# A change to a kernel

A Trainium2 kernel in raw Bass. Each change is traced through the code before it is run; then its result is given, and at the end why.

## The inputs

From the reference program:

~~~python
D_MODEL = 1024
BATCH = 1
SEQ = 128
DEPTH = 2
DEC_BATCH = 1
DEC_SEQ = 512
PAST_LEN = 128
GRID_W = 64
EPS = 1e-6
ROPE_THETA = 10000.0
CHUNK = 128
Q_BLOCK = 128
ATT_HEAD_DIM = 64
ATT_WIDTH = D_MODEL // 2
ATT_HEADS = ATT_WIDTH // ATT_HEAD_DIM
ATT_KV_HEADS = ATT_HEADS // 4
ATT_KV_WIDTH = ATT_KV_HEADS * ATT_HEAD_DIM
SSD_WIDTH = D_MODEL // 2
SSD_HEAD_DIM = 64
SSD_HEADS = SSD_WIDTH // SSD_HEAD_DIM
SSD_GROUPS = 2
SSD_STATE = 64
SSD_CONV = 5
SSD_XBC = SSD_WIDTH + 2 * SSD_GROUPS * SSD_STATE
L0_IN = ATT_WIDTH + 2 * ATT_KV_WIDTH + SSD_WIDTH + SSD_XBC + 2 * SSD_HEADS
RET_HEADS = 4
RET_QK_WIDTH = D_MODEL
RET_V_WIDTH = 2 * D_MODEL
RET_DK = RET_QK_WIDTH // RET_HEADS
RET_DV = RET_V_WIDTH // RET_HEADS
L1_IN = 2 * RET_QK_WIDTH + 2 * RET_V_WIDTH
D_FF = -(-8 * D_MODEL // (3 * 256)) * 256
kernel_name = "hybrid_ssd_gqa_retention_diffusion_step"
F32 = jnp.float32
~~~

The reference program's inputs, by name, type and shape:

~~~text
x_prompt: float32 [1, 128, 1024]
x_sample: float32 [1, 512, 1024]
c: float32 [1, 1024]
cache_k0: float32 [1, 128, 2, 64]
cache_v0: float32 [1, 128, 2, 64]
state_ssd0: float32 [1, 2, 8, 64, 64]
state_ret1: float32 [1, 2, 4, 256, 512]
c_ctx: float32 [1024]
l0_w_ada: float32 [1024, 6144]
l0_b_ada: float32 [6144]
l0_norm_mix: float32 [1024]
l0_norm_ffn: float32 [1024]
l0_w_in: float32 [1024, 2064]
l0_w_out: float32 [1024, 1024]
l0_q_gain: float32 [64]
l0_k_gain: float32 [64]
l0_conv_w: float32 [5, 768]
l0_conv_b: float32 [768]
l0_dt_bias: float32 [2, 8]
l0_a_log: float32 [2, 8]
l0_d_skip: float32 [8]
l0_ssd_gain: float32 [512]
l0_w_gate: float32 [1024, 2816]
l0_w_up: float32 [1024, 2816]
l0_w_down: float32 [2816, 1024]
l1_w_ada: float32 [1024, 6144]
l1_b_ada: float32 [6144]
l1_norm_mix: float32 [1024]
l1_norm_ffn: float32 [1024]
l1_w_in: float32 [1024, 6144]
l1_w_out: float32 [2048, 1024]
l1_decay: float32 [2, 4]
l1_ret_gain: float32 [2048]
l1_w_gate: float32 [1024, 2816]
l1_w_up: float32 [1024, 2816]
l1_w_down: float32 [2816, 1024]
final_norm: float32 [1024]
~~~

## The kernel

This version passes the check below. Parts that the changes do not touch are left out, as marked.

~~~python
import concourse.bass as bass
from concourse import mybir
from contextlib import ExitStack, contextmanager
P = 128
D = 1024
KT = D // P
N_CTX = 128
N_LAT = 512
N = N_CTX + N_LAT
TT = N // P
GRID_W = 64
LT = N_LAT // P
HALF = N // 2
PAST = 128
EPS = 1e-6
HD = 64
NH = 8
NKV = 2
ATT_W = NH * HD
KV_W = NKV * HD
QKV_W = ATT_W + 2 * KV_W
SSD_W = NH * HD
ST = SSD_W // P
XBC_T = ST + 2
TAPS = 5
PADDED = N + 8
RH = 4
DK = 256
DV = 512
VT = DV // P
STRIP = N_LAT + (LT - 1) * P
D_FF = 2816
FT = D_FF // P
CHUNKS = [(0, 8), (8, 8), (16, 6)]
W = 256
SLOT = KT * W
OFF_Z = QKV_W
OFF_X = OFF_Z + SSD_W
OFF_DT = OFF_X + XBC_T * P
DTS = 2 * NH
ATT_SCALE = HD ** -0.5
K_SCALE = DK ** -0.5
ADA_JOBS = 6 * D // W
NM, NF, FIN, COND, CONV_B, SSD_G, CONV_W = (0, 16), (8, 24), 32, 40, 56, 62, 66
N_ROWS = 96
SH, SC, GA = (0, 24), (8, 32), (16, 40)
class Line:
    def __init__(self, eng, own):
        self.e, self.last = eng, own
        self.made, self.took, self.turn, self.per = {}, {}, None, {}
    def value(self, name, n):
        return n if self.turn is None else n + self.turn * self.per.get(name, 0)
    def up(self, name, k=1):
        self.last = name
        return self.told(name, k)
    def told(self, name, k=1):
        self.made[name] = self.made.get(name, 0) + k
        return k
    def ended(self):
        return self.value(self.last, self.made[self.last])
    def next(self, name, k=1):
        self.took[name] = self.took.get(name, 0) + k
        return self.value(name, self.took[name])
    def due(self, name, behind):
        self.next(name)
        assert self.turn is None or self.took[name] > behind, name
        return self.took[name] > behind
    def now(self, name, behind=0):
        return self.value(name, self.took[name] - behind)
    def skip(self, name, k=1):
        self.took[name] = self.took.get(name, 0) + k
    @contextmanager
    def loop(self, turns, per):
        made, took = dict(self.made), dict(self.took)
        with self.e.Fori(0, turns) as i:
            self.turn, self.per = i, per
            yield i
        self.turn = None
        for now, was in ((self.made, made), (self.took, took)):
            for name in now:
                grown = now[name] - was.get(name, 0)
                assert grown in (0, per.get(name, 0)), (name, grown, per)
                now[name] += grown * (turns - 1)
SIGNALS = {
# ... lines 85 to 106 left out
    "a_ready cum_made cum_read": "log decays; their running sums made, copied",
    "xt_made xt_read bt_made bt_read cb_made cb_read": "x, B token-major and C.B, made and copied",
    "rows_made arg_ready diag_exp rows_read": "a head's sums along the tokens; the diagonal's exponents, exponentials; sums used",
    "m_ready y_made y_read": "a head's decayed C.B; its y made, copied",
    "wst_arg wst_exp bw_ready fs_made s_out_ready": "the steps of the prompt's final states",
    "aT_made aT_read y32_ready l0_mixed": "attention's output turned, read; y normed; all split",
    "silu_ready gu32_ready gu_hi gu_ready ffn_over": "SiLU(gate), its product with up, that one's parts; the FFN's buffers free",
    "head_used decay_exp arg1_ready strip_exp": "a head's small inputs used; decay rates, the strip's exponents and exponentials",
    "grow_ready grow_used wcol_ready": "decays along the tokens made, used; those of the prompt's keys",
    "qk_in rope_done v_in kp_made kw_ready": "q and k off the banks, rotated; v; the prompt's k turned, decayed",
    "score_made sc_ready y_part qg_ready state_done": "scores made, decayed, used; q decayed, times the cached state",
    "state_made fs_ready fs_out0 fs_out1": "a final state made, copied, in DRAM",
    "yr_read g_in z32_ready yg_hi yg_ready": "y copied; SiLU(g); their product and its parts",
    "final_ready out_T y_by_act y_by_dve": "half of the features normed; a piece turned, copied by ScalarE, by VectorE",
    "out": "a result is in DRAM",
}
class Floor:
    def __init__(self, nc):
        self.nc, self.at, self.top = nc, (nc.sbuf_base + 31) // 32 * 32, nc.sbuf_usable_end
    def __call__(self, name, shape, dt=mybir.dt.float32):
        size = 4
        for n in shape[1:]:
            size *= n
        t = self.nc.alloc_sbuf_tensor_at(name, shape, dt, offset=self.at)
        self.at += (size + 31) // 32 * 32
        assert self.at <= self.top, (name, self.at, self.top)
        return t
def trunk_kernel(nc, I, O):
    f32, f32r = mybir.dt.float32, mybir.dt.float32r
    ALU, ACT = mybir.AluOpType, mybir.ActivationFunctionType
    X = mybir.AxisListType.X
    ctx = ExitStack()
    with ctx:
# ... lines 140 to 142 left out
        h_hi, h_lo = sb("h_hi", [P, KT, N], f32r), sb("h_lo", [P, KT, N], f32r)
        h_end = sb.at
        raw = [sb(f"raw{s}", [P, SLOT]) for s in range(2)]
        w_hi = [sb(f"w_hi{s}", [P, SLOT], f32r) for s in range(2)]
        w_lo = [sb(f"w_lo{s}", [P, SLOT], f32r) for s in range(2)]
# ... lines 148 to 195 left out
        G_LEN = LT * (N_LAT + P)
# ... lines 197 to 220 left out
        v_tok = sb("v_tok", [P, TT, DV])
# ... lines 222 to 232 left out
        yR = qk
        sb.at = phase_at
        y_out = sb("y_out", [P, TT, D])
        acc = ctx.enter_context(nc.psum_tensor("acc", [P, 4, 512], f32))
        mix = ctx.enter_context(nc.psum_tensor("mix", [P, 4, 512], f32))
        accf, mixf = (t[:, :, :].rearrange("p a b -> p (a b)") for t in (acc, mix))
        ADA = mix[:, 3, 256:256 + 192].rearrange("p (l j c) -> p l j c", l=2, c=2)
        rB = mixf[:, 512:512 + N]
        ROWS = mix[0:4, 3, 0:W]
        S = {name: ctx.enter_context(nc.semaphore(name)) for names in SIGNALS for name in names.split()}
        block = ctx.enter_context(nc.Block())
        SEGS = [(0, slice(0, N_CTX), slice(0, N_CTX), 0),
                (0, slice(N_CTX, HALF), slice(N_CTX, HALF), 1),
                (1, slice(0, HALF), slice(HALF, N), 1)]
        PARTS = [(slice(0, N_CTX), 0), (slice(N_CTX, N), 1)]
        tok = lambda t: slice(t * P, (t + 1) * P)
        pad = lambda t: slice(0, P) if t == 0 else slice(4 + t * P, 4 + (t + 1) * P)
        LAT = slice(4 + P, 4 + P + N_LAT)
        pair = lambda r: acc[:, 2 * r:2 * r + 2, 0:HALF]
        halves = lambda t: t.rearrange("p (b n) -> p b n", b=2)
        units = [(t, h) for t in range(TT) for h in range(NH)]
        COPIER = ["y_by_act" if n < TT or n % 2 else "y_by_dve" for n in range(2 * TT)]
        copied = lambda n: COPIER[:n + 1].count(COPIER[n])
        @block.sync
        def _(eng):
            sp = Line(eng, "sp")
            job, ada = [0], [0]
            def kpn(w):
                return w.rearrange("(k p) n -> p k n", p=P)
            def load(dst, src, name):
                k = dst.shape[1]
                for a, b in ((0, k // 2), (k // 2, k)):
                    eng.dma_start(dst[:, a:b, :], src[:, a:b, :]).then_inc(S[name], sp.up(name, 16))
            def slot():
                s = job[0] % 2
                job[0] += 1
                if sp.due(f"w_lo{s}", 1):
                    eng.wait_ge(S[f"w_lo{s}"], sp.now(f"w_lo{s}", 1))
                return s
            def panel(src, cols=W):
                s = slot()
                k = src.shape[1]
                load(raw[s][:, 0:k * cols].rearrange("p (k n) -> p k n", n=cols), src, f"raw_in{s}")
            def gate_up(gate, up, f):
                s = slot()
                v = raw[s][:, :].rearrange("p (k n) -> p k n", n=W)
                for a, w in ((0, gate), (P, up)):
                    ins = eng.dma_start(v[:, :, a:a + P], kpn(w)[:, :, bass.ds(f, P)])
                    ins.then_inc(S[f"raw_in{s}"], sp.up(f"raw_in{s}", 16))
            def first_panel(n):
                dst = first_slots[n][:, :].rearrange("p (k n) -> p k n", n=W)
                load(dst, kpn(I["l0_w_ada"])[:, :, n * W:(n + 1) * W], f"first_in{n}")
            def ada_panel(w, n):
                s = ada[0] % 2
                ada[0] += 1
                if sp.due("ada_used", 2):
                    eng.wait_ge(S["ada_used"], sp.now("ada_used", 2))
                load(ada_raw[s][:, :].rearrange("p (k n) -> p k n", n=W), kpn(w)[:, :, bass.ds(n, W)], f"ada_in{s}")
# ... lines 291 to 306 left out
            def aside(dst, src, slow=False):
                eng.dma_start(dst, src, allow_slow_non_contiguous=slow).then_inc(S["l0_in"], sp.up("l0_in", 16))
# ... lines 309 to 328 left out
            for n in range(8, ADA_JOBS):
                s = n % 2
                if n < 10:
                    eng.wait_ge(S[f"w_lo{s}"], 4)
                else:
                    eng.wait_ge(S["ada_used"], n - 1)
# ... lines 335 to 358 left out
                    for j in range(4):
                        panel(kpn(down)[:, f0:f0 + nf, j * W:j * W + W])
            ffn(0)
            w_in, w_out = kpn(I["l1_w_in"]), I["l1_w_out"]
            per = {"raw_in0": 128, "raw_in1": 128, "w_lo0": 4, "w_lo1": 4}
            with sp.loop(RH, per) as h:
                panel(w_in[:, :, bass.ds(h * DK, W)])
                panel(w_in[:, :, bass.ds(h * DK + D, W)])
                for j in range(2):
                    panel(w_in[:, :, bass.ds(h * DV + j * W + 2 * D, W)])
                for j in range(2):
                    panel(w_in[:, :, bass.ds(h * DV + j * W + 4 * D, W)])
                for j in range(2):
                    panel(w_out.rearrange("(h k p) n -> p (h k) n", p=P, k=VT)[:, bass.ds(h * VT, VT), j * 2 * W:(j + 1) * 2 * W], 2 * W)
            ffn(1)
            for n in range(2 * TT):
                half, t = divmod(n, TT)
                eng.wait_ge(S[COPIER[n]], copied(n))
                cols = slice(half * 512, (half + 1) * 512)
                dst = O[0][0, :, cols] if t == 0 else O[1][0, (t - 1) * P:t * P, cols]
                eng.dma_start(dst, y_out[:, t, cols]).then_inc(S["out"], sp.up("out", 16))
            eng.wait_ge(S[sp.last], sp.ended())
            for b in range(2):
                eng.wait_ge(S[f"fs_out{b}"], 32 * RH)
        @block.tensor
        def _(eng):
# ... lines 385 to 387 left out
            def next_tile():
                r = tile[0] % 2
                tile[0] += 1
                if pe.due(f"acc_free{r}", 1):
                    eng.wait_ge(S[f"acc_free{r}"], pe.now(f"acc_free{r}", 1))
                return r
            def next_job():
                s = job[0] % 2
                job[0] += 1
                eng.wait_ge(S[f"w_lo{s}"], pe.next(f"w_lo{s}"))
                return s
            def tile_a(s, xh, xl, kts, col, cols=W, came=None, h_from=None):
                r = next_tile()
                for k in range(kts):
                    if came:
                        eng.wait_ge(S[came], pe.next(came))
                    if h_from is not None:
                        eng.wait_ge(S["h_ready"], h_from + k + 1)
                    for n, (w, x) in enumerate(((w_hi[s], xh), (w_hi[s], xl), (w_lo[s], xh))):
                        for b in range(2):
                            last = mm(acc[:, 2 * r + b, 0:HALF], w[:, k * cols + col:k * cols + col + P],
                                      x[:, k, b * HALF:(b + 1) * HALF],
                                      start=(k == 0 and n == 0), stop=(k == kts - 1 and n == 2))
                last.then_inc(S[f"acc_ready{r}"], pe.up(f"acc_ready{r}"))
            def first_pair(s):
                r = [next_tile() for _ in range(2)]
                for k in range(KT):
                    eng.wait_ge(S["h_ready"], pe.next("h_ready"))
                    for c in range(2):
                        for n, (w, x) in enumerate(((w_hi[s], h_hi), (w_hi[s], h_lo), (w_lo[s], h_hi))):
                            for b in range(2):
                                last = mm(acc[:, 2 * r[c] + b, 0:HALF], w[:, k * W + c * P:k * W + (c + 1) * P],
                                          x[:, k, b * HALF:(b + 1) * HALF],
                                          start=(k == 0 and n == 0), stop=(k == KT - 1 and n == 2))
                        if k == KT - 1:
                            last.then_inc(S[f"acc_ready{r[c]}"], pe.up(f"acc_ready{r[c]}"))
            def tile_b(s, t, came=None):
                r = next_tile()
                for k in range(KT):
                    if came:
                        eng.wait_ge(S[came], pe.next(came))
                    for n, (x, w) in enumerate(((h_hi, w_hi[s]), (h_hi, w_lo[s]), (h_lo, w_hi[s]))):
                        last = mm(acc[:, 2 * r, 0:W], x[:, k, tok(t)], w[:, k * W:(k + 1) * W],
                                  start=(k == 0 and n == 0), stop=(k == KT - 1 and n == 2))
                last.then_inc(S[f"acc_ready{r}"], pe.up(f"acc_ready{r}"))
            def ada_turn(l, n, rows=2):
                eng.wait_ge(S["row_in"], pe.next("row_in"))
                for c in range(2):
                    last = mm(ADA[:, l, bass.ds(n * 2 + c, 1), :].rearrange("p o c -> p (o c)"),
                              ada_row[0:rows, c * P:(c + 1) * P], ident[0:2, 0:2] if rows == 2 else fold[:, :], start=True, stop=True)
                last.then_inc(S["ada_turned"], pe.up("ada_turned"))
# ... lines 439 to 455 left out
            def split_ada_job(l, n, turn_rows):
                ada_turn(l, n - 1, turn_rows)
                eng.wait_ge(S["ada_lo"], pe.next("ada_lo"))
                for k in range(KT):
                    cols = slice(k * W, (k + 1) * W)
                    mm(ROWS, sc4[:, k, :], ada_hi[:, cols], start=(k == 0), stop=False)
                    last = mm(ROWS[0:2, :], sc4[:, k, 0:2], ada_lo[:, cols], start=False, stop=(k == KT - 1))
                last.then_inc(S["ada_used"], pe.up("ada_used"))
            def rms_sum():
                eng.wait_ge(S["sq_done"], pe.next("sq_done"))
                for t in range(TT):
                    last = mm(mixf[:, t:t + 1], sq_sum[:, tok(t)], ones[:, 0:1], start=True, stop=True)
                last.then_inc(S["stat"], pe.up("stat"))
            def rms_back():
                eng.wait_ge(S["rinv"], pe.next("rinv"))
                for t in range(TT):
                    last = mm(mixf[:, 512 + t * P:512 + (t + 1) * P],
                              stt[:, 4, t:t + 1].broadcast_to([P, P]), ident[:, :], start=True, stop=True)
                last.then_inc(S["rb"], pe.up("rb"))
            def rms():
                rms_sum()
                rms_back()
# ... lines 478 to 537 left out
            U = len(units)
# ... lines 539 to 584 left out
            for t in range(TT):
# ... lines 586 to 589 left out
                last.then_inc(S["xt_made"], pe.up("xt_made"))
            eng.transpose(acc[:, 2, 0:P], conv[:, ST, pad(0)], ident[:, :]).then_inc(S["bt_made"], pe.up("bt_made"))
            for g in range(2):
                B, C = (conv[HD * g:HD * g + HD, ST + m, :] for m in range(2))
# ... lines 594 to 662 left out
                def gate_up(f, s_, first):
                    s = next_job()
                    if first:
                        first_pair(s)
                    else:
                        tile_a(s, h_hi, h_lo, KT, 0)
                        tile_a(s, h_hi, h_lo, KT, P)
                    if l == 0:
                        split_ada_job(1, f + s_ + 2, 2 if first else 4)
# ... lines 672 to 683 left out
                    for j in range(4):
                        s = next_job()
                        tile_a(s, gu_hi, gu_lo, nf, 0, came="gu_ready" if j == 0 else None)
                        tile_a(s, gu_hi, gu_lo, nf, P)
            ffn(0)
            ada_turn(1, ADA_JOBS - 1, 4)
            rms()
            pe.skip("h_ready", KT)
            h_made = pe.now("h_ready")
            per = {"w_lo0": 4, "w_lo1": 4, "acc_free0": 13, "acc_free1": 13, "acc_ready0": 13, "acc_ready1": 13,
                   "rope_done": 1, "kp_made": 1, "kw_ready": 1, "head_in": 16 * 8, "score_made": 5, "sc_ready": 5,
                   "y_part": 5, "qg_ready": 2, "state_done": 2, "v_in": 1, "state_made": 4, "fs_ready": 4, "yr_read": 1,
                   "sq_done": 1, "stat": 1, "rinv": 1, "rb": 1, "yg_ready": 4}
            with pe.loop(RH, per):
                for j in range(2):
                    s = next_job()
                    for c in range(2):
                        tile_a(s, h_hi, h_lo, KT, c * P, h_from=h_made - KT if j == c == 0 else None)
                for j in range(2):
                    s = next_job()
                    for t in range(TT):
                        tile_b(s, t)
                eng.wait_ge(S["acc_free0"], pe.now("acc_free0"))
                eng.wait_ge(S["acc_free1"], pe.now("acc_free1"))
                eng.wait_ge(S["rope_done"], pe.next("rope_done"))
                for k in range(2):
                    last = eng.transpose(mix[:, 0, k * P:(k + 1) * P], qk[:, 2 + k, 0:P], ident[:, :])
                last.then_inc(S["kp_made"], pe.up("kp_made"))
                def score(J):
                    n = N_LAT if J < LT else N_CTX
                    i0, j0 = (N_CTX, (J + 1) * P) if J < LT else (0, 0)
                    for k in range(2):
                        last = mm(mix[:, 1 + J % 2, 0:n], qk[:, 2 + k, j0:j0 + P], qk[:, k, i0:i0 + n],
                                  start=(k == 0), stop=(k == 1))
                    last.then_inc(S["score_made"], pe.up("score_made"))
                def states(b):
                    eng.wait_ge(S["qg_ready"], pe.next("qg_ready"))
                    for v in range(VT):
                        for k in range(2):
                            last = mm(acc[:, v, :], S0[:, b, k, v * P:(v + 1) * P], qg[:, k, :],
                                      start=(b == 0 and k == 0), stop=(b == 1 and k == 1))
                    last.then_inc(S["state_done"], pe.up("state_done"))
                score(0)
                score(1)
                eng.wait_ge(S["head_in"], pe.next("head_in", 16 * 8))
                states(0)
                eng.wait_ge(S["v_in"], pe.next("v_in"))
                for J in range(LT + 1):
                    eng.wait_ge(S["sc_ready"], pe.next("sc_ready"))
                    if J == LT:
                        eng.wait_ge(S["kw_ready"], pe.next("kw_ready"))
                    for v in range(VT):
                        if J < LT:
                            last = mm(acc[:, v, :], v_tok[:, J + 1, v * P:(v + 1) * P], sc_sb[:, J % 2, :], start=False, stop=False)
                        else:
                            last = mm(mix[:, 0, v * P:(v + 1) * P], v_tok[:, 0, v * P:(v + 1) * P], sc_p[:, :], start=True, stop=True)
# ... lines 740 to 742 left out
                def final_state(n):
                    b, k = divmod(n, 2)
                    if n >= 2:
                        eng.wait_ge(S["fs_ready"], pe.next("fs_ready"))
                    ins = mm(mix[:, 1 + n % 2, :], kw[:, b, k * P:(k + 1) * P], v_tok[:, 0, :], start=True, stop=True)
                    ins.then_inc(S["state_made"], pe.up("state_made"))
                final_state(0)
                final_state(1)
# ... lines 751 to 757 left out
                tile_a(s, h_hi, h_lo, KT, P)
                eng.wait_ge(S["fs_ready"], pe.next("fs_ready", 2))
                rms_back()
                s = next_job()
# ... lines 762 to 779 left out
        def _(eng):
            ac = Line(eng, "act")
            act = eng.activation
            job, tile = [0], [0]
            def split_hi():
                s = job[0] % 2
                job[0] += 1
                eng.wait_ge(S[f"raw_in{s}"], ac.next(f"raw_in{s}", 32))
                act(w_hi[s][:, :], raw[s][:, :], ACT.Copy).then_inc(S[f"w_hi{s}"], ac.up(f"w_hi{s}"))
            def ada_rows(rows=2):
                eng.wait_ge(S["ada_used"], ac.next("ada_used"))
                act(ada_row[0:rows, :], ROWS[0:rows, :], ACT.Copy).then_inc(S["row_in"], ac.up("row_in"))
            def split_ada_hi(s):
                eng.wait_ge(S[f"ada_in{s}"], ac.next(f"ada_in{s}", 32))
                eng.wait_ge(S["ada_used"], ac.now("ada_used"))
                act(ada_hi[:, :], ada_raw[s][:, :], ACT.Copy).then_inc(S["ada_hi"], ac.up("ada_hi"))
            def tile_of():
                r = tile[0] % 2
                tile[0] += 1
                eng.wait_ge(S[f"acc_ready{r}"], ac.next(f"acc_ready{r}"))
                return r
            def pass_tiles(n):
                for _ in range(n - 1):
                    ac.skip(f"acc_ready{tile[0] % 2}")
                    tile[0] += 1
                tile_of()
            def root(n=TT):
                eng.wait_ge(S["mean"], ac.next("mean"))
                act(stt[:, 1, 0:n], stt[:, 0, 0:n], ACT.Sqrt).then_inc(S["root"], ac.up("root"))
            def modulate(l, m):
                for k in range(KT):
                    eng.wait_ge(S["normed"], ac.next("normed"))
                    for cols, c in PARTS:
                        ins = act(h_hi[:, k, cols], nbuf[k % 4][:, cols], ACT.Identity, bias=mod[l][:, SH[m] + k, c:c + 1])
                    ins.then_inc(S["h_hi"], ac.up("h_hi"))
            def small(dst, src):
                eng.dma_start(dst, src).then_inc(S["setup_in"], ac.up("setup_in", 16))
# ... lines 817 to 830 left out
            eng.wait_ge(S[ac.last], ac.ended())
            act(sc4[:, :, 0:2], scond[:, :, :], ACT.Copy).then_inc(S["sc_hi"], ac.up("sc_hi"))
            for n in range(6):
                ada_rows()
# ... lines 835 to 841 left out
            for j in range(8):
                if j == 3:
                    eng.wait_ge(S["l0_in"], ac.next("l0_in", 16 * 13))
                    act(dtw_hi[:, :, :], dtw[:, :, :], ACT.Copy).then_inc(S["dtw_hi"], ac.up("dtw_hi"))
                if j < 3:
                    for t in range(TT):
# ... lines 848 to 881 left out
                if j == 5:
                    r = tile_of()
                    act(halves(dtT), acc[0:DTS, 2 * r:2 * r + 2, 0:HALF], ACT.Copy).then_inc(S["act"], ac.up("act"))
                    eng.wait_ge(S[ac.last], ac.ended())
                    eng.sem_inc(S[f"acc_free{r}"], ac.told(f"acc_free{r}"))
# ... lines 887 to 903 left out
            eng.wait_ge(S["kT_made"], ac.next("kT_made"))
            act(kT[:, :], accf[:, 0:N + PAST], ACT.Copy).then_inc(S["act"], ac.up("act"))
            for t in range(TT):
                eng.wait_ge(S["qT_made"], ac.next("qT_made"))
# ... lines 908 to 939 left out
            for t in range(TT):
                eng.wait_ge(S["aT_made"], ac.next("aT_made"))
                ins = act(h_hi[:, 0:ST, tok(t)], acc[:, 2 + t % 2, :].rearrange("p (j n) -> p j n", j=4), ACT.Copy)
                ins.then_inc(S["h_hi"], ac.up("h_hi"))
            split_hi()
            pass_tiles(4)
            split_hi()
            root()
            for j in range(ST):
                eng.wait_ge(S["y32_ready"], ac.next("y32_ready"))
                act(h_hi[:, ST + j, :], y_buf[j % 2], ACT.Copy).then_inc(S["h_hi"], ac.up("h_hi"))
            pass_tiles(4)
            split_hi()
# ... lines 953 to 984 left out
                        pass_tiles(2)
                        if not (l == 1 and f0 == CHUNKS[-1][0] and j >= 2):
                            split_hi()
            for s in range(2):
                ac.skip(f"ada_in{s}", 32)
            ffn(0)
            root()
            eng.wait_ge(S["gain_ready"], ac.next("gain_ready"))
            modulate(1, 0)
            per = {"acc_ready0": 13, "acc_ready1": 13, "acc_free0": 9, "acc_free1": 9, "raw_in0": 128, "raw_in1": 128,
                   "w_hi0": 4, "w_hi1": 4, "qk_in": 1, "v_in": 1, "head_in": 128, "decay_exp": 1, "arg1_ready": 1, "strip_exp": 1,
                   "grow_used": 2, "grow_ready": 2, "wcol_ready": 1, "mean": 1, "root": 1, "z32_ready": 4, "yg_hi": 4, "yg_ready": 4,
                   "g_in": 4, "state_made": 4, "fs_ready": 4, "fs_out0": 32, "fs_out1": 32, "act": 18}
            with ac.loop(RH, per):
                for j in range(2):
                    for c in range(2):
                        r = tile_of()
                        ins = act(halves(qk[:, 2 * j + c, :]), pair(r), ACT.Copy, scale=1.0 if j == 0 else K_SCALE)
                        ins.then_inc(S["act"], ac.up("act"))
                        eng.wait_ge(S[ac.last], ac.ended())
                        eng.sem_inc(S[f"acc_free{r}"], ac.told(f"acc_free{r}"))
                    split_hi()
                    if j == 0:
                        eng.wait_ge(S["head_in"], ac.next("head_in", 128))
                        act(acol[:, :], acol[:, :], ACT.Exp).then_inc(S["decay_exp"], ac.up("decay_exp"))
                eng.wait_ge(S[ac.last], ac.ended())
                eng.sem_inc(S["qk_in"], ac.told("qk_in"))
                eng.wait_ge(S["arg1_ready"], ac.next("arg1_ready"))
                act(strip[:, :], strip[:, :], ACT.Exp).then_inc(S["strip_exp"], ac.up("strip_exp"))
                act(grow[:, :], ramp[:, 0, :], ACT.Exp, scale=acol[:, 0:1]).then_inc(S["grow_ready"], ac.up("grow_ready"))
                for b in range(2):
                    ins = act(wcol[:, b:b + 1], pcol[:, b:b + 1], ACT.Exp, scale=acol[:, b:b + 1])
                ins.then_inc(S["wcol_ready"], ac.up("wcol_ready"))
                for j in range(2):
                    for t in range(TT):
                        r = tile_of()
                        act(v_tok[:, t, j * W:(j + 1) * W], acc[:, 2 * r, 0:W], ACT.Copy).then_inc(S["act"], ac.up("act"))
                        eng.wait_ge(S[ac.last], ac.ended())
                        eng.sem_inc(S[f"acc_free{r}"], ac.told(f"acc_free{r}"))
                    split_hi()
                eng.wait_ge(S[ac.last], ac.ended())
                eng.sem_inc(S["v_in"], ac.told("v_in"))
                eng.wait_ge(S["grow_used"], ac.next("grow_used"))
                act(grow[:, :], ramp[:, 1, :], ACT.Exp, scale=acol[:, 1:2]).then_inc(S["grow_ready"], ac.up("grow_ready"))
                eng.wait_ge(S["grow_used"], ac.next("grow_used"))
                for n in range(4):
                    eng.wait_ge(S["state_made"], ac.next("state_made"))
                    if n >= 2:
                        eng.wait_ge(S[f"fs_out{n % 2}"], ac.next(f"fs_out{n % 2}", 16))
                    act(tbuf[:, n % 2, 0:DV], mix[:, 1 + n % 2, :], ACT.Copy).then_inc(S["fs_ready"], ac.up("fs_ready"))
                def y_high(v):
                    eng.wait_ge(S["z32_ready"], ac.next("z32_ready"))
                    act(yg_hi[:, v, :], h32[:, :], ACT.Copy).then_inc(S["yg_hi"], ac.up("yg_hi"))
                for v in range(VT):
                    r = tile_of()
# ... lines 1040 to 1046 left out
                    eng.sem_inc(S["g_in"], ac.told("g_in"))
# ... lines 1048 to 1069 left out
        def _(eng):
            v = Line(eng, "dve")
            tt, ts, st3 = eng.tensor_tensor, eng.tensor_scalar, eng.scalar_tensor_tensor
            job, tile = [0], [0]
            def split_lo():
                s = job[0] % 2
                job[0] += 1
                eng.wait_ge(S[f"w_hi{s}"], v.next(f"w_hi{s}"))
                ins = tt(w_lo[s][:, :], raw[s][:, :], w_hi[s][:, :].bitcast(f32), ALU.subtract)
                ins.then_inc(S[f"w_lo{s}"], v.up(f"w_lo{s}"))
            def pass_tiles(n):
                for _ in range(n):
                    v.skip(f"acc_ready{tile[0] % 2}")
                    tile[0] += 1
            def tile_of():
                r = tile[0] % 2
                tile[0] += 1
                eng.wait_ge(S[f"acc_ready{r}"], v.next(f"acc_ready{r}"))
                return r
            def square_in(src, first):
                if first:
                    tt(sq_sum[:, :], src, src, ALU.mult).then_inc(S["dve"], v.up("dve"))
                    eng.wait_ge(S[v.last], v.ended())
                else:
                    tt(sq[:, :], src, src, ALU.mult).then_inc(S["dve"], v.up("dve"))
                    eng.wait_ge(S[v.last], v.ended())
                    tt(sq_sum[:, :], sq_sum[:, :], sq[:, :], ALU.add).then_inc(S["dve"], v.up("dve"))
                    eng.wait_ge(S[v.last], v.ended())
            def inverse_root(n, name="dve"):
                m, r, y, t, out = (stt[:, i, 0:n] for i in range(5))
                eng.wait_ge(S["root"], v.next("root"))
                eng.reciprocal(y, r).then_inc(S["dve"], v.up("dve"))
                eng.wait_ge(S[v.last], v.ended())
                tt(t, y, y, ALU.mult).then_inc(S["dve"], v.up("dve"))
                eng.wait_ge(S[v.last], v.ended())
                tt(t, t, m, ALU.mult).then_inc(S["dve"], v.up("dve"))
                eng.wait_ge(S[v.last], v.ended())
                ts(t, t, -0.5, 1.5, ALU.mult, ALU.add).then_inc(S["dve"], v.up("dve"))
                eng.wait_ge(S[v.last], v.ended())
                tt(out, y, t, ALU.mult).then_inc(S[name], v.up(name))
            def rms_to_inverse(width, before=None):
                eng.wait_ge(S[v.last], v.ended())
                eng.sem_inc(S["sq_done"], v.told("sq_done"))
                if before:
                    before()
                eng.wait_ge(S["stat"], v.next("stat"))
                ts(stt[:, 0, 0:TT], mixf[:, 0:TT], 1.0 / width, EPS, ALU.mult, ALU.add).then_inc(S["mean"], v.up("mean"))
                inverse_root(TT, "rinv")
            def rms(width, meanwhile=None):
                rms_to_inverse(width)
                if meanwhile:
                    meanwhile()
                eng.wait_ge(S["rb"], v.next("rb"))
            def modulate(l, m):
                def normed(k):
                    for cols, c in PARTS:
                        ins = st3(nbuf[k % 4][:, cols], xT[:, k, cols], gain[l][m][:, k, c:c + 1], rB[:, cols], ALU.mult, ALU.mult)
                    ins.then_inc(S["normed"], v.up("normed"))
                normed(0)
                for k in range(KT):
                    if k + 1 < KT:
                        if k >= 3:
                            eng.wait_ge(S["h_ready"], v.made["h_ready"] - 2)
                        normed(k + 1)
                    eng.wait_ge(S["normed"], v.made["normed"] - (k + 1 < KT))
                    eng.wait_ge(S["h_hi"], v.next("h_hi"))
                    for cols, c in PARTS:
                        ins = st3(h_lo[:, k, cols], nbuf[k % 4][:, cols], mod[l][:, SH[m] + k, c:c + 1],
                                  h_hi[:, k, cols].bitcast(f32), ALU.add, ALU.subtract)
                    ins.then_inc(S["h_ready"], v.up("h_ready"))
                eng.wait_ge(S[v.last], v.ended())
            def mods(l, a, b):
                tt(mod[l][:, a:b, :], ADA[:, l, a:b, :],
                         b_ada[:, l, a:b].unsqueeze(2).broadcast_to([P, b - a, 2]), ALU.add).then_inc(S["mod_read"], v.up("mod_read"))
                eng.wait_ge(S[v.last], v.ended())
            def gains(l, m):
                row = (NM, NF)[m][l]
                for c in range(2):
                    ins = st3(gain[l][m][:, :, c], mod[l][:, SC[m]:SC[m] + KT, c], 1.0, vec[:, row:row + KT], ALU.add, ALU.mult)
                return ins
            def into_x(l, m, d, squares=True):
                r = tile_of()
                for b, src, dst, c in SEGS:
                    ins = st3(xT[:, d, dst], acc[:, 2 * r + b, src], mod[l][:, GA[m] + d, c:c + 1], xT[:, d, dst], ALU.mult, ALU.add)
                ins.then_inc(S["dve"], v.up("dve"))
                eng.wait_ge(S[v.last], v.ended())
                eng.sem_inc(S[f"acc_free{r}"], v.told(f"acc_free{r}"))
                eng.wait_ge(S[v.last], v.ended())
                if squares:
                    square_in(xT[:, d, :], d == 0)
# ... lines 1160 to 1272 left out
            U = len(units)
# ... lines 1274 to 1323 left out
            def y_in(h):
                eng.wait_ge(S["y_made"], v.next("y_made"))
                dst = yT[HD * (h % 2):HD * (h % 2) + HD, h // 2, :]
                eng.tensor_copy(dst[:, 0:N_CTX], mix[0:HD, 2, (h % 2) * P:(h % 2 + 1) * P])
                ins = eng.tensor_copy(dst[:, N_CTX:], mix[0:HD, h % 2, :])
                ins.then_inc(S["y_read"], v.up("y_read"))
            for h in range(NH):
# ... lines 1331 to 1367 left out
                eng.wait_ge(S["rows_read"], v.next("rows_read"))
                eng.wait_ge(S["dve"], v.made["dve"])
                for J in range(LT):
                    if J < LT - 1:
# ... lines 1372 to 1396 left out
            for t in range(TT):
                eng.wait_ge(S["aT_made"], v.next("aT_made"))
                eng.wait_ge(S["h_hi"], v.next("h_hi"))
                ins = tt(h_lo[:, 0:ST, tok(t)], acc[:, 2 + t % 2, :].rearrange("p (j n) -> p j n", j=4), h_hi[:, 0:ST, tok(t)].bitcast(f32), ALU.subtract)
                ins.then_inc(S["aT_read"], v.up("aT_read"))
# ... lines 1402 to 1420 left out
            def y_normed(j):
                ins = st3(y_buf[j % 2], zT[:, j, :], vec[:, SSD_G + j:SSD_G + j + 1], rB, ALU.mult, ALU.mult)
                ins.then_inc(S["y32_ready"], v.up("y32_ready"))
            y_normed(0)
            for j in range(ST):
                if j + 1 < ST:
                    y_normed(j + 1)
                eng.wait_ge(S["h_hi"], v.next("h_hi"))
                ins = tt(h_lo[:, ST + j, :], y_buf[j % 2], h_hi[:, ST + j, :].bitcast(f32), ALU.subtract)
                ins.then_inc(S["h_ready"], v.up("h_ready"))
# ... lines 1431 to 1474 left out
            def layer1_modulation():
                eng.wait_ge(S["ada_turned"], v.next("ada_turned", 24))
                mods(1, 0, 48)
                gains(1, 0)
                gains(1, 1).then_inc(S["gain_ready"], v.up("gain_ready"))
                eng.wait_ge(S[v.last], v.ended())
            rms(D, layer1_modulation)
            modulate(1, 0)
            eng.wait_ge(S["l1_in"], v.next("l1_in", 16 * 5))
            eng.wait_ge(S[v.last], v.ended())
            eng.sem_inc(S["head_used"], v.told("head_used"))
            per = {"acc_ready0": 13, "acc_ready1": 13, "acc_free0": 4, "acc_free1": 4, "w_hi0": 4, "w_hi1": 4, "w_lo0": 4, "w_lo1": 4,
                   "head_in": 128, "decay_exp": 1, "arg1_ready": 1, "strip_exp": 1, "grow_ready": 2, "grow_used": 2, "wcol_ready": 1,
                   "qk_in": 1, "rope_done": 1, "kp_made": 1, "kw_ready": 1, "score_made": 5, "sc_ready": 5, "y_part": 5,
                   "qg_ready": 2, "state_done": 2, "yr_read": 1,
                   "sq_done": 1, "stat": 1, "mean": 1, "root": 1, "rinv": 1, "rb": 1,
                   "g_in": 4, "z32_ready": 4, "yg_hi": 4, "yg_ready": 4, "head_used": 1}
            per["dve"] = 45
            flat = lambda a: a.rearrange("p a n -> p (a n)")
            with v.loop(RH, per):
                split_lo()
# ... lines 1496 to 1509 left out
                split_lo()
                eng.wait_ge(S["qk_in"], v.next("qk_in"))
                for m in range(2):
                    a, b = qk[:, 2 * m, N_CTX:], qk[:, 2 * m + 1, N_CTX:]
# ... lines 1514 to 1518 left out
                    tt(a, r[0], r[1], ALU.subtract)
                    tt(b, r[2], r[3], ALU.add).then_inc(S["rope_done" if m else "dve"], v.up("rope_done" if m else "dve"))
                    eng.wait_ge(S[v.last], v.ended())
                eng.wait_ge(S["strip_exp"], v.next("strip_exp"))
                ins = tt(strip[:, (LT - 1) * P:LT * P], strip[:, (LT - 1) * P:LT * P], ident[:, :], ALU.add)
                ins.then_inc(S["dve"], v.up("dve"))
                eng.wait_ge(S[v.last], v.ended())
                def decayed(b):
                    eng.wait_ge(S["grow_ready"], v.next("grow_ready"))
                    ins = tt(qg[:, :, :], qk[:, 0:2, N_CTX:], grow[:, :].unsqueeze(1).broadcast_to([P, 2, N_LAT]), ALU.mult)
                    ins.then_inc(S["qg_ready"], v.up("qg_ready"))
                    eng.wait_ge(S[v.last], v.ended())
                    eng.sem_inc(S["grow_used"], v.told("grow_used"))
                decayed(0)
                for j in range(2):
                    pass_tiles(TT)
                    split_lo()
                eng.wait_ge(S["kp_made"], v.next("kp_made"))
                eng.wait_ge(S["wcol_ready"], v.next("wcol_ready"))
                for b in range(2):
                    ins = ts(kw[:, b, :], mix[:, 0, 0:DK], wcol[:, b:b + 1], None, ALU.mult)
                ins.then_inc(S["kw_ready"], v.up("kw_ready"))
                for J in range(LT + 1):
                    eng.wait_ge(S["score_made"], v.next("score_made"))
                    if J == 0:
                        eng.wait_ge(S[v.last], v.ended())
# ... lines 1545 to 1556 left out
                eng.tensor_copy(yR[:, :, 0:N_CTX], mix[:, 0, :].rearrange("p (a n) -> p a n", a=VT))
                eng.tensor_copy(yR[:, :, N_CTX:], acc[:, :, :]).then_inc(S["yr_read"], v.up("yr_read"))
                eng.wait_ge(S[v.last], v.ended())
                for j in range(VT):
# ... lines 1561 to 1566 left out
                for n in range(VT):
                    eng.wait_ge(S["g_in"], v.next("g_in"))
                    tt(h32[:, :], tbuf[:, n % 2, :], yR[:, n, :], ALU.mult).then_inc(S["z32_ready"], v.up("z32_ready"))
                    eng.wait_ge(S[v.last], v.ended())
# ... lines 1571 to 1595 left out
        def _(eng):
# ... lines 1597 to 1606 left out
            with po.loop(RH, per) as h:
# ... lines 1608 to 1620 left out
                for n in range(4):
                    b, k = divmod(n, 2)
                    eng.wait_ge(S["fs_ready"], po.next("fs_ready"))
                    eng.sem_inc(S["pool_go"], 1)
                    ins = eng.dma_start(one(O[5][0, b, o, k * P:(k + 1) * P, :]), tbuf[:, n % 2, 0:DV])
# ... lines 1626 to 1628 left out
_INS = ["x_prompt", "x_sample", "c", "cache_k0", "cache_v0", "state_ssd0", "state_ret1", "c_ctx",
# ... lines 1630 to 1633 left out
_OUTS = [(1, N_CTX, D), (1, N_LAT, D), (1, N_CTX, NKV, HD), (1, N_CTX, NKV, HD),
# ... lines 1635 to 1641 left out
    def rope(dim):
        f = dim // 4
        inv = np.float32(10000.0) ** (-np.arange(f, dtype=np.float32) / np.float32(f))
        ang = np.concatenate([row[:, None] * inv, col[:, None] * inv], axis=1).astype(np.float32)
        return np.stack([np.cos(ang.astype(np.float64)), np.sin(ang.astype(np.float64))])
# ... lines 1647 to 1654 left out
def kernel(**inputs):
# ... lines 1656 to 1660 left out
    arrays, ins, outs = {}, {}, []
    given = {name: _np.ascontiguousarray(inputs[name]) for name in _INS}
    for name, a in {**given, **_constants()}.items():
        arrays[f"in_{name}_dram"] = a
        ins[name] = nc.dram_tensor(f"in_{name}_dram", a.shape, _mybir.dt.from_np(a.dtype), kind="ExternalInput").ap()
    for i, shape in enumerate(_OUTS):
        outs.append(nc.dram_tensor(f"out_{i}_dram", shape, _mybir.dt.float32, kind="ExternalOutput").ap())
# ... lines 1668 to 1671 left out
~~~

## The check

Each version is built for the chip and then run in the instruction-level simulator with its race detector on. The run must end, and the outputs must be finite and agree with the reference within bounds. A version can fail by a data race, a semaphore race, a deadlock, NaN or inf, wrong values, a read of memory that it has not written, or a refusal by the build. The simulator fills memory that was never written with NaN and refuses most reads of bytes that still belong to an earlier tile.

## Change 1, to the kernel above

~~~diff
--- before.py
+++ after.py
@@ -113,7 +113,7 @@
     "silu_ready gu32_ready gu_hi gu_ready ffn_over": "SiLU(gate), its product with up, that one's parts; the FFN's buffers free",
     "head_used decay_exp arg1_ready strip_exp": "a head's small inputs used; decay rates, the strip's exponents and exponentials",
     "grow_ready grow_used wcol_ready": "decays along the tokens made, used; those of the prompt's keys",
-    "qk_in rope_done v_in kp_made kw_ready": "q and k off the banks, rotated; v; the prompt's k turned, decayed",
+    "qk_in rope_done v_made v_in kp_made kw_ready": "q and k off the banks, rotated; a tile of v made; v off the banks; the prompt's k turned, decayed",
     "score_made sc_ready y_part qg_ready state_done": "scores made, decayed, used; q decayed, times the cached state",
     "state_made fs_ready fs_out0 fs_out1": "a final state made, copied, in DRAM",
     "yr_read g_in z32_ready yg_hi yg_ready": "y copied; SiLU(g); their product and its parts",
@@ -239,6 +239,7 @@
         ADA = mix[:, 3, 256:256 + 192].rearrange("p (l j c) -> p l j c", l=2, c=2)
         rB = mixf[:, 512:512 + N]
         ROWS = mix[0:4, 3, 0:W]
+        V_BANKS = [acc[:, t, :] for t in range(4)] + [mix[:, 3, :]]
         S = {name: ctx.enter_context(nc.semaphore(name)) for names in SIGNALS for name in names.split()}
         block = ctx.enter_context(nc.Block())
         SEGS = [(0, slice(0, N_CTX), slice(0, N_CTX), 0),
@@ -365,7 +366,7 @@
                 panel(w_in[:, :, bass.ds(h * DK, W)])
                 panel(w_in[:, :, bass.ds(h * DK + D, W)])
                 for j in range(2):
-                    panel(w_in[:, :, bass.ds(h * DV + j * W + 2 * D, W)])
+                    panel(w_in[:, j * KT // 2:(j + 1) * KT // 2, bass.ds(h * DV + 2 * D, DV)], DV)
                 for j in range(2):
                     panel(w_in[:, :, bass.ds(h * DV + j * W + 4 * D, W)])
                 for j in range(2):
@@ -690,7 +691,7 @@
             rms()
             pe.skip("h_ready", KT)
             h_made = pe.now("h_ready")
-            per = {"w_lo0": 4, "w_lo1": 4, "acc_free0": 13, "acc_free1": 13, "acc_ready0": 13, "acc_ready1": 13,
+            per = {"w_lo0": 4, "w_lo1": 4, "acc_free0": 8, "acc_free1": 8, "acc_ready0": 8, "acc_ready1": 8, "v_made": TT,
                    "rope_done": 1, "kp_made": 1, "kw_ready": 1, "head_in": 16 * 8, "score_made": 5, "sc_ready": 5,
                    "y_part": 5, "qg_ready": 2, "state_done": 2, "v_in": 1, "state_made": 4, "fs_ready": 4, "yr_read": 1,
                    "sq_done": 1, "stat": 1, "rinv": 1, "rb": 1, "yg_ready": 4}
@@ -699,12 +700,18 @@
                     s = next_job()
                     for c in range(2):
                         tile_a(s, h_hi, h_lo, KT, c * P, h_from=h_made - KT if j == c == 0 else None)
+                for r in range(2):
+                    eng.wait_ge(S[f"acc_free{r}"], pe.now(f"acc_free{r}"))
                 for j in range(2):
                     s = next_job()
                     for t in range(TT):
-                        tile_b(s, t)
-                eng.wait_ge(S["acc_free0"], pe.now("acc_free0"))
-                eng.wait_ge(S["acc_free1"], pe.now("acc_free1"))
+                        for k in range(KT // 2):
+                            x, cols = j * KT // 2 + k, slice(k * DV, (k + 1) * DV)
+                            for n, (a, w) in enumerate(((h_hi, w_hi[s]), (h_hi, w_lo[s]), (h_lo, w_hi[s]))):
+                                last = mm(V_BANKS[t], a[:, x, tok(t)], w[:, cols],
+                                          start=(x == 0 and n == 0), stop=(x == KT - 1 and n == 2))
+                        if j == 1:
+                            last.then_inc(S["v_made"], pe.up("v_made"))
                 eng.wait_ge(S["rope_done"], pe.next("rope_done"))
                 for k in range(2):
                     last = eng.transpose(mix[:, 0, k * P:(k + 1) * P], qk[:, 2 + k, 0:P], ident[:, :])
@@ -991,10 +998,10 @@
             root()
             eng.wait_ge(S["gain_ready"], ac.next("gain_ready"))
             modulate(1, 0)
-            per = {"acc_ready0": 13, "acc_ready1": 13, "acc_free0": 9, "acc_free1": 9, "raw_in0": 128, "raw_in1": 128,
+            per = {"acc_ready0": 8, "acc_ready1": 8, "acc_free0": 4, "acc_free1": 4, "v_made": TT, "raw_in0": 128, "raw_in1": 128,
                    "w_hi0": 4, "w_hi1": 4, "qk_in": 1, "v_in": 1, "head_in": 128, "decay_exp": 1, "arg1_ready": 1, "strip_exp": 1,
                    "grow_used": 2, "grow_ready": 2, "wcol_ready": 1, "mean": 1, "root": 1, "z32_ready": 4, "yg_hi": 4, "yg_ready": 4,
-                   "g_in": 4, "state_made": 4, "fs_ready": 4, "fs_out0": 32, "fs_out1": 32, "act": 18}
+                   "g_in": 4, "state_made": 4, "fs_ready": 4, "fs_out0": 32, "fs_out1": 32, "act": 8}
             with ac.loop(RH, per):
                 for j in range(2):
                     for c in range(2):
@@ -1015,15 +1022,12 @@
                 for b in range(2):
                     ins = act(wcol[:, b:b + 1], pcol[:, b:b + 1], ACT.Exp, scale=acol[:, b:b + 1])
                 ins.then_inc(S["wcol_ready"], ac.up("wcol_ready"))
-                for j in range(2):
-                    for t in range(TT):
-                        r = tile_of()
-                        act(v_tok[:, t, j * W:(j + 1) * W], acc[:, 2 * r, 0:W], ACT.Copy).then_inc(S["act"], ac.up("act"))
-                        eng.wait_ge(S[ac.last], ac.ended())
-                        eng.sem_inc(S[f"acc_free{r}"], ac.told(f"acc_free{r}"))
-                    split_hi()
-                eng.wait_ge(S[ac.last], ac.ended())
-                eng.sem_inc(S["v_in"], ac.told("v_in"))
+                split_hi()
+                for t in range(TT):
+                    eng.wait_ge(S["v_made"], ac.next("v_made"))
+                    ins = act(v_tok[:, t, :], V_BANKS[t], ACT.Copy)
+                ins.then_inc(S["v_in"], ac.up("v_in"))
+                split_hi()
                 eng.wait_ge(S["grow_used"], ac.next("grow_used"))
                 act(grow[:, :], ramp[:, 1, :], ACT.Exp, scale=acol[:, 1:2]).then_inc(S["grow_ready"], ac.up("grow_ready"))
                 eng.wait_ge(S["grow_used"], ac.next("grow_used"))
@@ -1483,7 +1487,7 @@
             eng.wait_ge(S["l1_in"], v.next("l1_in", 16 * 5))
             eng.wait_ge(S[v.last], v.ended())
             eng.sem_inc(S["head_used"], v.told("head_used"))
-            per = {"acc_ready0": 13, "acc_ready1": 13, "acc_free0": 4, "acc_free1": 4, "w_hi0": 4, "w_hi1": 4, "w_lo0": 4, "w_lo1": 4,
+            per = {"acc_ready0": 8, "acc_ready1": 8, "acc_free0": 4, "acc_free1": 4, "w_hi0": 4, "w_hi1": 4, "w_lo0": 4, "w_lo1": 4,
                    "head_in": 128, "decay_exp": 1, "arg1_ready": 1, "strip_exp": 1, "grow_ready": 2, "grow_used": 2, "wcol_ready": 1,
                    "qk_in": 1, "rope_done": 1, "kp_made": 1, "kw_ready": 1, "score_made": 5, "sc_ready": 5, "y_part": 5,
                    "qg_ready": 2, "state_done": 2, "yr_read": 1,
@@ -1530,9 +1534,8 @@
                     eng.wait_ge(S[v.last], v.ended())
                     eng.sem_inc(S["grow_used"], v.told("grow_used"))
                 decayed(0)
-                for j in range(2):
-                    pass_tiles(TT)
-                    split_lo()
+                split_lo()
+                split_lo()
                 eng.wait_ge(S["kp_made"], v.next("kp_made"))
                 eng.wait_ge(S["wcol_ready"], v.next("wcol_ready"))
                 for b in range(2):
~~~

### Trace

1. Hunks in order.
   - SIGNALS gains `v_made`.
   - `V_BANKS` names acc banks 0 to 3 and mix bank 3.
   - The sync loop loads v's weights as two panels of [4 k-tiles, 512 columns].
   - The PE `per` drops `acc_free`/`acc_ready` from 13 to 8 and adds `v_made: TT`.
   - The PE body moves the two `acc_free` waits ahead of v, and replaces ten `tile_b` calls by accumulation over two jobs into five banks, with `v_made` raised per bank in job 1.
   - The ScalarE `per` is changed.
   - The ScalarE body moves one `split_hi()` ahead of the v copies, makes five whole-bank copies with `v_in` on the last, then calls `split_hi()` again.
   - The VectorE `per` is changed.
   - VectorE loses two `pass_tiles(TT)` and keeps two `split_lo()`.

2. Panels. `j * KT // 2` gives 0 and 4, and the ends are 4 and 8. With `cols=DV`, the view is `raw[s][:, 0:2048]`, exactly SLOT = 2048. `load` cuts at k = 2, so two DMAs raise 32, as `split_hi` expects. Columns `h*512 + 2048` for 512 are those the two old panels covered. This place is sound.

3. Counts. The old turn had 4 (q, k) + 10 (v) + 4 (g) + 8 (out) = 26 tiles, 13 per parity. Without v it has 16, so 8 per parity on all three engines. ScalarE's `acc_free` was 2 + 5 + 2 = 9 and becomes 4. `act` was 4 + 10 + 4 = 18 and becomes 8. `v_made` is made 5 times and taken 5 times per turn. `v_in` grows by 1. The assertions in `loop` hold as far as the printed lines show.

4. Matmul shapes. The stationary operand is `a[:, x, tok(t)]` at [128,128], the moving one is `w[:, cols]` at [128,512], and the output is 512 fp32, which is one bank. `start` is set only at x = 0, n = 0. The Trainium skill states that the first matmul of a group clears the written bits of its own bank only, so five open groups in five banks do not disturb each other. Trip j=0 covers x = 0..3 and trip j=1 covers x = 4..7, matching the panels. The arithmetic is right.

5. Is mix bank 3 free? ROWS and ADA live there. `split_ada_job` runs only for l == 0, and `mods(1, 0, 48)` reads ADA before `modulate(1, 0)`, whose `h_ready` the PE awaits in the first `tile_a`. In the loop, scores and final states use mix banks 1 and 2, the transposes and prompt output bank 0, and `rms_back` columns 512 to 1151, banks 1 and 2. On later turns the PE has already passed `v_in`. Nothing printed collides here.

6. Are acc banks safe to overwrite with v? `pe.now("acc_free{r}")` with nothing behind asks for every tile taken so far, including the k tiles. ScalarE raises it after its copies end. Safe on entry.

7. How far ahead does ScalarE split weights? At the FFN's end the code skips the split for `l == 1`, last chunk, `j >= 2`: the final two of four jobs trigger none. So finishing job n permits splitting job n+2 into the same slot. A turn's jobs are q, k, v0, v1, g0, g1, o0, o1, in slots 0,1,0,1,0,1,0,1. In the loop, `split_hi()` after the two q tiles is v0 into slot 0; after the two k tiles it is v1 into slot 1.

8. Which job is the new unguarded `split_hi()`? The third call of the turn is g0, slot 0. It writes `w_hi[0]`, the buffer holding v0. The old code reached it only after five `tile_of()` waits, each on a tile of v0, so the PE had finished reading. The new code reaches it straight after the `wcol` exponentials, before the first `v_made` wait. Does anything else order it behind the PE?
   - `split_hi` waits only on `raw_in0`. The g0 load is held by `slot()` until the previous `w_lo0`, meaning VectorE has split v0. That is exactly the point at which the PE may begin v0, not when it ends.
   - The preceding ScalarE waits are `acc_ready` for k's tiles, `head_in` and `arg1_ready`. The k tiles precede v0 in PE order. `head_in` is the head's small inputs. `arg1_ready` comes from partly unprinted VectorE lines, but VectorE's printed waits up to `decayed(0)` are on `w_hi`, `qk_in`, `strip_exp` and `grow_ready`, none raised by v0's matmuls. The PE raises no semaphore during v0: `v_made` is raised only at `j == 1`.

   So no increment from the PE can stand between its reads of `w_hi[0]` for v0 and ScalarE's overwrite. v0 takes 5 × 4 × 3 = 60 matmuls of 512 columns, a long window. On turn 0 the pair is already unordered.

9. The same exposure on the low parts: VectorE's fourth `split_lo()` waits on the early `w_hi0` and then writes `w_lo[0]`, which v0 still reads as `w_lo[s]`. Formerly the `w_hi0` wait carried the guard through ScalarE; now it carries none. Slot 1 differs: the second `split_hi()` follows `v_made` reaching 5, when v1 has been read, so g1 is ordered.

10. The moved `acc_free` waits. Formerly they stood after v and ensured ScalarE had emptied acc. Now the PE, after v's last matmul, waits on `rope_done`, transposes into mix bank 0, runs `score(0)` and `score(1)` into mix banks 1 and 2, waits `head_in` and `qg_ready`, and calls `states(0)`, whose first matmul writes `acc[:, 0, :]` and which goes on to bank 3. Only afterwards comes `eng.wait_ge(S["v_in"], ...)`. Could `qg_ready` imply the copies? `decayed(0)` needs the first `grow_ready`, which ScalarE raises before any v copy. `rope_done` needs `qk_in`, also earlier. So ScalarE's reads of acc banks 0 to 3 and the PE's state writes are unordered: a second race, and a possible PSUM bank conflict. It is narrower in time, since bank 0's copy may well be done, yet no semaphore says so.

11. Does any cycle form? ScalarE's early split needs g0's load, which needs v0's `w_lo0`, which needs v0's `w_hi0`, already done. The PE needs `w_lo` for v1, split earlier. Everything progresses, so a hang is not indicated.

12. `v_in` on the last of five copies: ScalarE is strict FIFO by the Trainium skill, and the `wcol` pair signals likewise. Not a fault.

13. Weighing. Two faults stand, both accesses without order: `w_hi[0]`/`w_lo[0]` rewritten for g0 while the PE reads v0, and acc overwritten by `states(0)` before `v_in`. The first is met first, in turn 0, and holds on every schedule as an absence of ordering. Corrupted v values would follow from it, but a race detector should report the access itself earlier. The forecast is a data race.

Verdict before the run: it fails with a data race (chance of passing: 3 in 100).

### Result

The version failed with a data race.

~~~text
RaceCondition: Single-core race (core 0)
WRITE(w_hi0_54) without proper synchronization with prior op READ(w_hi0_54) which is PE instruction #6045, but this WRITE is only synchronized with PE instructions through #6018.
Prior Instruction I-5889 :  PE Matmult out=[dt.float32@acc_set+1024:[[2048, 128], [1, 512]]] in=[dt.float32r@w_hi0_54_set:[[2048, 128], [1, 512]], dt.float32r@h_lo_51_set+256:[[5120, 128], [1, 128]]] start_tensor_calc=False stop_tensor_calc=False tile_size=(128, 128) tile_position=(0, 0) 
Current Instruction I-9452 : ACT Activation wait:S[raw_in0]>=R[Activation_tmp_9449] out=[dt.float32r@w_hi0_54_set:[[2048, 128], [1, 2048]]] in=[dt.float32@raw0_52_set:[[2048, 128], [1, 2048]], 0, 1, 0] func=ActivationFunctionType.Copy  update:S[w_hi0]++1
~~~

## Trying a fix

Step 8 holds: I-9452 is g0's split rewriting w_hi0_54, read by PE #6045 (I-5889) for v0 but ordered only through #6018. It needs the first `v_made`, which covers v0 and guards step 9's `w_lo[0]`. Step 10's `states(0)` needs `v_in` first.

~~~diff
--- before.py
+++ after.py
@@ -734,6 +734,6 @@
                 score(1)
                 eng.wait_ge(S["head_in"], pe.next("head_in", 16 * 8))
+                eng.wait_ge(S["v_in"], pe.next("v_in"))
                 states(0)
-                eng.wait_ge(S["v_in"], pe.next("v_in"))
                 for J in range(LT + 1):
                     eng.wait_ge(S["sc_ready"], pe.next("sc_ready"))
@@ -1023,7 +1023,8 @@
                     ins = act(wcol[:, b:b + 1], pcol[:, b:b + 1], ACT.Exp, scale=acol[:, b:b + 1])
                 ins.then_inc(S["wcol_ready"], ac.up("wcol_ready"))
-                split_hi()
                 for t in range(TT):
                     eng.wait_ge(S["v_made"], ac.next("v_made"))
+                    if t == 0:
+                        split_hi()
                     ins = act(v_tok[:, t, :], V_BANKS[t], ACT.Copy)
                 ins.then_inc(S["v_in"], ac.up("v_in"))
~~~

The first `v_made` follows every v0 matmul, so both g0 splits come after their readers, the low one through `w_hi0`. `v_in` puts the five bank copies before `states(0)`. No count changes. No cycle appears: v1's weights are split earlier, and the copies need nothing later from the PE. The remaining risk is an unprinted use of mix bank 3 or of the old per-tile waits. Chance of passing: 88 in 100.

The patched version passed the check.

The pass confirms that the two edits together remove the reported race; no run tested the `v_in` hunk alone, and the patched version was not run on a chip. The patch cures the fault. It orders slightly more than needed: the first `v_made` also waits for v1's 12 matmuls on tile 0, and `v_in` covers mix bank 3 too.

## Why change 1 failed

When one engine rewrites a buffer that another engine reads, a semaphore raised after the last read must order the rewrite, directly or through a chain of waits. The rule comes from the message and from the Trainium skill's account of engines that synchronise only through semaphores. Before the change, the five `tile_of()` waits protected slot 0, and the PE's two `acc_free` waits after v protected the acc banks. A chip can lose v's weights the same way (not run).

The trace in hindsight. The forecast was right. Steps 7 and 8 decided it. Step 7 infers the two splits before the loop from a partly left-out `ffn`; the buffer that the message names confirms the slot. Step 8's view of `arg1_ready` rested on left-out VectorE lines; the message's limit of #6018 settles that doubt.

Step 9's race on `w_lo[0]` and step 10's on acc were not reported in any run. The patched version has neither: the split that raises `w_hi0` now follows the first `v_made`, and the wait for `v_in` stands before `states(0)`.

To carry over. When a change drops per-tile waits ahead of a prefetch into a buffer with reused slots, find which job the prefetch writes and check that a semaphore from the last reader of that slot's old job still precedes it. Check the reuse of the accumulator banks that those waits guarded in the same way.
